# A change to a kernel

A Trainium2 kernel in Tile. Each change is traced through the code before it is run; then its result is given, and at the end why.

## The inputs

From the reference program:

~~~python
D_MODEL = 1024
BATCH = 1
SEQ = 2048
DEPTH = 1
DEC_BATCH = 1
DEC_SEQ = 64
PAST_LEN = 4096
CHUNK = 64
Q_BLOCK = 128
H_A = 4
DK_A = 64
DV_A = 2 * DK_A
W_A = H_A * DV_A
H_B = 4
DK_B = 128
DV_B = 128
W_B = H_B * DV_B
QK_A = H_A * 2 * DK_A
QK_B = H_B * DK_B
W_IN = 2 * QK_A + 2 * W_A + 2 * QK_B + 2 * W_B + 2 * D_MODEL
EPS = 1e-6
kernel_name = "hybrid_diffattn_retention_stream_step"
_drawn_inputs = setup_inputs
def setup_inputs(seed: int = 0) -> dict:
    key = jax.random.key(seed)
    ks = jax.random.split(key, 20)
    f32 = jnp.float32
    nrm = lambda k, shape: jax.random.normal(k, shape, f32)
    return {
        "x_prompt": nrm(ks[0], (BATCH, SEQ, D_MODEL)),
        "x_sample": nrm(ks[1], (DEC_BATCH, DEC_SEQ, D_MODEL)),
        "cache_k_diff": nrm(ks[2], (DEPTH, DEC_BATCH, PAST_LEN, H_A, 2, DK_A)),
        "cache_v_diff": nrm(ks[3], (DEPTH, DEC_BATCH, PAST_LEN, H_A, DV_A)),
        "state_ret": nrm(ks[4], (DEPTH, DEC_BATCH, H_B, DK_B, DV_B)),
        "norm_g": 1.0 + 0.02 * nrm(ks[5], (DEPTH, D_MODEL)),
        "w_in": nrm(ks[6], (DEPTH, D_MODEL, W_IN)) * D_MODEL ** -0.5,
        "b_gate": 0.01 * nrm(ks[7], (DEPTH, 2, D_MODEL)),
        "qn_g": 1.0 + 0.02 * nrm(ks[8], (DEPTH, DK_A)),
        "kn_g": 1.0 + 0.02 * nrm(ks[9], (DEPTH, DK_A)),
        "lam_q1": 0.1 * nrm(ks[10], (DEPTH, DK_A)),
        "lam_k1": 0.1 * nrm(ks[11], (DEPTH, DK_A)),
        "lam_q2": 0.1 * nrm(ks[12], (DEPTH, DK_A)),
        "lam_k2": 0.1 * nrm(ks[13], (DEPTH, DK_A)),
        "subln_g": 1.0 + 0.02 * nrm(ks[14], (DEPTH, DV_A)),
        "w_o_diff": nrm(ks[15], (DEPTH, W_A, D_MODEL)) * W_A ** -0.5,
        "w_o_ret": nrm(ks[16], (DEPTH, W_B, D_MODEL)) * W_B ** -0.5,
        "w_out": nrm(ks[17], (DEPTH, D_MODEL, D_MODEL)) * D_MODEL ** -0.5,
    }
def setup_inputs(seed=0):
    import zlib
    import numpy as np
    out = dict(_drawn_inputs(seed))
    spreads = {}
    factors = {'b_gate': 8.0, 'qn_g': 8.0, 'lam_q1': 8.0, 'lam_q2': 3.18, 'subln_g': 8.0}
    for name, (base, spread) in spreads.items():
        noise = np.random.default_rng([zlib.crc32(name.encode()), seed]).standard_normal(out[name].shape)
        drawn = base * np.exp(spread * noise) if base else spread * noise
        out[name] = __import__('jax').numpy.asarray(drawn.astype(out[name].dtype))
    for name, factor in factors.items():
        out[name] = (out[name] * factor).astype(out[name].dtype)
    return out
~~~

## The kernel

This version passes the check below. Parts that the changes do not touch are left out, as marked.

~~~python
from contextlib import ExitStack
import numpy as np
import concourse.bass as bass
import concourse.tile as tile
from concourse import mybir
F32 = mybir.dt.float32
F32R = mybir.dt.float32r
F16 = mybir.dt.float16
AF = mybir.ActivationFunctionType
ALU = mybir.AluOpType
AX = mybir.AxisListType
PSUM = bass.MemoryType.PSUM
T = 2048
NS = 64
TT = T + NS
D = 1024
KC = 8
PAST = 4096
EPS = 1e-6
SLOPES = [2.0 ** -2, 2.0 ** -4, 2.0 ** -6, 2.0 ** -8]
GAMMA = [1.0 - 2.0 ** (-5.0 - h) for h in range(4)]
KB_SCALE = 128.0 ** -0.5
GW = 264
FARW = 1920
NEAR0 = 384
ROWS = 10
BUFS = {"thi": 1, "tlo": 2, "ev": 3, "q": 2, "K": 4, "V": 4, "ath": 2, "atl": 2,
        "ws": 3, "w": 16, "r_o": 1, "r_sq": 1, "r_hi": 1, "r_lo": 1, "state": 1,
        "mm": 2, "s": 2, "at": 2, "pv": 1, "tp": 1,
        "oz": 7, "og": 8, "ga": 3, "gb": 3, "wst": 4, "mo": 4, "xr": 8, "cap": 6}
LAT = 250.0
SLACK = 400.0
PACE = 700.0
LATE = 1000.0
LAND = 2000.0
DMA_LAT = 2600.0
# ... lines 37 to 44 stand in the diff
HALVES = [[(a, 0, 0), (b, 0, 1), (b, 1, 0), (a, 1, 1)] for a, b in ((0, 1), (1, 0))]
class Res:
    def __init__(self, n):
        self.free = [0.0] * n
class Task:
    def __init__(self, gen, prio, seq):
        self.gen, self.prio, self.seq, self.wake = gen, prio, seq, 0.0
class Hybrid:
    def __init__(self, tc, ins, outs):
        self.tc = tc
        self.nc = tc.nc
        self.i = ins
        self.o = outs
        self.pe = self.act = self.dve = self.pool = self.dma = 0.0
        self.tasks = []
        self.seq = 0
        self.res = {k: Res(n) for k, n in BUFS.items()}
        self.res["row"] = Res(ROWS)
        self.live = {"z": 0, "w": 0, "r": 0}
        self.done = set()
    def spawn(self, gen, prio, zone=None):
        if zone:
            gen = self.counted(gen, zone)
            self.live[zone] += 1
        self.seq += 1
        self.tasks.append(Task(gen, prio, self.seq))
# ... lines 71 to 73 left out
    def loop(self):
        while self.tasks:
# ... lines 76 to 81 left out
            if best is None:
                self.pe = min(t.wake for t in self.tasks if not callable(t.wake))
                continue
# ... lines 85 to 98 left out
    def has(self, *tags):
        return all(self.res[t].free for t in tags)
# ... lines 101 to 108 left out
    def V(self, n, ready=0.0, rate=1.05):
        self.dve = max(self.dve, ready) + rate * n + 155
        return self.dve + LAT
# ... lines 112 to 118 left out
    def st(self, dst, src, nbytes=0):
# ... lines 120 to 143 left out
    def consts(self):
# ... lines 145 to 194 left out
        for _ in range(9):
# ... lines 196 to 198 left out
    def rsqrt_small(self, ms, n, ready):
# ... lines 200 to 211 left out
        for _ in range(3):
            self.tr = self.V(70, self.act)
        return y
    def xtiles(self, half):
        i = self.i
        t = [(i["x_prompt"][0, 1024 * half + 128 * j:1024 * half + 128 * j + 128, :], 128,
              j // 4, (j % 4) * 128) for j in range(8)]
        if half == 0:
            t.append((i["x_sample"][0], 64, 1, 512))
        return t
    def x_alloc(self, seg):
        xp = self.xp
        n = (512, 576)[seg]
        self.xh[seg] = xp.tile([128, KC, n], F32R, tag=f"xh{seg}", name=f"xh{seg}")
        self.xl[seg] = xp.tile([128, KC, n], F32R, tag=f"xl{seg}", name=f"xl{seg}")
    def x_prep(self):
        self.xq = []
        self.xin = []
        self.xfly = 0
        gn = tg = None
        yield from self.take("row")
        jk = self.row("xjk")
# ... lines 234 to 240 stand in the diff
            self.xq.append(None)
            tx = self.ld(xt, src, 4096 * r)
            if j == 0:
                yield from self.take("row")
                gz = self.row("gz")
                self.nc.vector.memset(gz[:, :512], 0.0)
                self.nc.gpsimd.memset(gz[:, 512:], 0.0)
                tg = self.ld(gz[0:1, :], self.i["norm_g"][0:1, :], 4096)
                self.ld(self.ident, self.i["c_ident"], 1 << 16)
                gn = [self.psum("s") for _ in range(2)]
                self.gz = (gz, tg)
            self.xin.append([xt, jk, gn, tx, tg, r, seg, col, left])
            yield self.pe
        yield lambda: left[0] == 0
        self.give("s", self.dve + LAT, 2)
        self.give("row", self.dve + LAT)
    def x_roots(self):
        nc = self.nc
        yield from self.take("row")
        self.dg = self.row("dg")
        for j in range(8):
            yield lambda: self.rooting < 2
# ... lines 263 to 268 left out
    def x_root(self, j, xt, t):
        nc = self.nc
        yield t
        st = self.sp.tile([128, 3], F32, tag="x_st", name="x_st")
# ... lines 273 to 291 left out
        self.rooted.append(t)
    def x_scaled(self):
        nc = self.nc
        for p in range(4):
            yield from self.take("row", 2)
            xT = [self.row("xT") for _ in range(2)]
# ... lines 298 to 323 left out
            self.xscaled.append((xT, t))
# ... lines 325 to 334 left out
                self.seg_free[seg] = None
                self.x_alloc(seg)
            yield t
            for k in range(2):
                for c in range(0, 4, 2):
                    ks = slice(4 * k + c, 4 * k + c + 2)
                    hi = self.xh[seg][:, ks, col:col + 256]
                    lo = self.xl[seg][:, ks, col:col + 256]
                    xk = xT[k][:, 256 * c:256 * c + 512].rearrange("p (c t) -> p c t", c=2)
                    nc.scalar.copy(hi, xk)
                    t2 = self.A(512, self.pe)
                    nc.vector.tensor_sub(lo, xk, hi.bitcast(F32))
                    t2 = self.V(612, t2)
                self.give("row", t2)
                yield self.act - PACE
            self.xt_ready += [t2, t2]
    def spread(self):
        gz, t = self.gz
        self.until(t)
        for k, ps in enumerate(self.xin[0][2]):
            yield from self.take("s")
# ... lines 356 to 362 stand in the diff
    def warm(self, n):
        ps = self.psum("at")
        for _ in range(n):
            self.nc.tensor.matmul(ps[:, 0:128], self.ones, self.ones, start=True, stop=True)
            self.P(512)
    def norm_sums(self, j):
        nc = self.nc
        xt, jk, gn, t, tg, r, seg, col, left = self.xin[j]
        st = self.sp.tile([128, 3], F32, tag="x_st", name="x_st")
        ss, ms, y = (st[:r, k:k + 1] for k in range(3))
        nc.scalar.activation(jk[:r], xt, AF.Square, accum_out=ss)
        self.xin[j] += [ss, ms, y, self.A(1024, max(self.pe, t), 190)]
    def norm_log(self, j):
        nc = self.nc
        ss, ms, y, t = self.xin[j][9:]
        nc.scalar.activation(y, ss, AF.Ln, scale=1.0 / D, bias=self.epst[:y.shape[0]])
        nc.scalar.activation(y, y, AF.Exp, scale=-0.5)
        self.A(1, 0, 100)
        self.xin[j].append(self.A(1, 0, 40))
    def norm_mean(self, j):
        ss, ms, y, t = self.xin[j][9:13]
        self.nc.vector.tensor_scalar(ms, ss, 1.0 / D, EPS, op0=ALU.mult, op1=ALU.add)
        self.V(100, t)
    def norm_root(self, j):
        nc = self.nc
        ss, ms, y, t, t2 = self.xin[j][9:]
        nc.vector.tensor_scalar(ms, y, y, ms, op0=ALU.mult, op1=ALU.mult)
        nc.vector.tensor_scalar(ms, ms, -0.5, 1.5, op0=ALU.mult, op1=ALU.add)
        nc.vector.tensor_scalar(y, y, ms, 128.0, op0=ALU.mult, op1=ALU.mult)
        for _ in range(3):
            self.V(60, t2)
    def norm_scale(self, j):
        xt, jk, gn, tx, tg, r, seg, col, left, ss, ms, y, t, t2 = self.xin[j]
        for k, g in enumerate(gn):
            sl = slice(512 * k, 512 * k + 512)
            self.nc.vector.scalar_tensor_tensor(out=xt[:, sl], in0=xt[:, sl], scalar=y, in1=g[:r],
# ... lines 399 to 405 stand in the diff
        for q in range(2):
            tag = "tp" if q == 0 else "pv"
            yield from self.take(tag)
            tp = self.psum(tag)
            for c in range(4):
                nc.tensor.transpose(tp[:, c * r:(c + 1) * r],
                                    xt[:, (4 * q + c) * 128:(4 * q + c + 1) * 128],
                                    self.ident[:r, :r])
                t = self.P(256)
            pv = tp[:, :4 * r].rearrange("p (c t) -> p c t", c=4)
            hi = self.xh[seg][:, 4 * q:4 * q + 4, col:col + r]
            lo = self.xl[seg][:, 4 * q:4 * q + 4, col:col + r]
            nc.scalar.copy(hi, pv)
            nc.vector.tensor_sub(lo, pv, hi.bitcast(F32))
            t2 = self.V(4 * r, self.A(4 * r, t))
            self.give(tag, t2)
            if r == 64:
# ... lines 423 to 430 stand in the diff
    def w_load(self):
        for half in range(2):
# ... lines 433 to 438 stand in the diff
                    pool = {"ws": self.wp, "ev": self.ep}.get(tag, self.ap)
                    if wide:
                        st = self.sb(pool, [128, 512], tag, "ws")
                        src = self.i["w_in"][0, 128 * q:128 * q + 128, c0:c0 + 512]
                    else:
                        st = self.sb(pool, [128, 2, 256], tag)
                        src = self.i["w_in"][0, 256 * q:256 * q + 256, c0:c0 + 256] \
                            .rearrange("(c p) n -> p c n", p=128)
                    t = self.ld(st, src, 1 << 18)
                    self.wst.append((st, t, tag))
                    self.wloads += 1
                    yield self.pe
# ... lines 451 to 457 stand in the diff
        u = q % 2 if shape[1:] == [2, 512] else 0
        if u == 0:
            for tag in tags:
                yield from self.take(tag)
            self.wroom = [self.sb(pool, shape, tag, n, F32R) for tag, n in zip(tags, ("wh", "wl"))]
        if not wide:
            return self.wroom, tags
        return [w[:, u] for w in self.wroom], tags if u == shape[1] - 1 else ()
    def w_split(self):
        yield lambda: self.opened
        while self.pieces:
            low = yield from self.w_piece(True)
            yield from low
    def w_piece(self, wait):
        wide, nw, q = self.pieces.pop(0)
        n = self.npiece = self.npiece + 1
        yield lambda: len(self.wst) > 0
        st, t, tag = self.wst.pop(0)
        (h, l), tags = yield from self.w_room(wide, nw, q)
        if wait and t > self.pe:
# ... lines 478 to 487 stand in the diff
            self.nc.gpsimd.tensor_sub(l, st, h.bitcast(F32))
            t = self.G(512, t)
        self.give(tag, t)
        if wide:
            self.wq.append((h, l, t, tags, th))
        else:
            self.wq.append((h[:, 0], l[:, 0], t, (), th))
            self.wq.append((h[:, 1], l[:, 1], t, tags, th))
        yield self.pe
    def w_unit(self, us, c):
        if len(us) <= c:
            yield lambda: len(self.wq) > 0
            us.append(self.wq.pop(0))
        u = us[c]
        if u[2] > self.pe:
            yield u[2]
        return u
    def mm_group(self, ps, n, us, wsl, x, wfirst, last, between=None):
        nc = self.nc
        seg, xsl = x
        if ps.shape[0] == 64:
            both = self.both
        for c in range(KC):
            a, b, _, tags, _ = yield from self.w_unit(us, c)
# ... lines 512 to 526 left out
            if c == KC - 1 and ps.shape[0] == 64:
                self.xs_left -= 1
                if self.xs_left == 0:
                    self.give("row", self.pe + LAT)
            if c % 2 and c < KC - 1:
                yield self.pe
                if between:
                    yield from between(c)
    def opening(self, fin):
        nc = self.nc
        tiles = self.xtiles(0)
        self.seg_free = [None, None]
        self.x_alloc(0)
        self.x_alloc(1)
        yield from self.take("row")
        self.xs = self.sb(self.ap, [128, KC, 128], "row", "xs", F32R)
        self.xs_left = 4
        us, low = [], []
        yield lambda: len(self.xin) > 0
        self.norm_sums(0)
        self.norm_log(0)
        self.norm_mean(0)
# ... lines 549 to 564 stand in the diff
        yield from self.take("mm")
# ... lines 566 to 571 stand in the diff
                self.norm_log(2)
                self.norm_mean(2)
                self.norm_root(2)
                continue
            if not us:
                assert len(self.wq) == KC
                us += [self.wq.pop(0) for _ in range(len(self.wq))]
            h, l, t, _, th = us[c]
            x, w = (xl if k == "X" else xh)[:, c, :128], l if k == "L" else h
            self.until(t if k == "L" else th)
            nc.tensor.matmul(ps, x, w, start=(k, c) == ("H", 0), stop=(k, c) == ("L", KC - 1))
            self.P(512)
            if k == "L":
                yield self.pe
        self.spawn(fin(ps, 128, 1, 0, self.pe + LAT), 0, "w")
        self.norm_scale(2)
        self.opened = True
        for j in range(1, 9):
            def between(c):
                if c == 1 and j + 2 < 9:
                    yield lambda: len(self.xin) > j + 2
                    self.norm_sums(j + 2)
                    self.norm_log(j + 2)
                if c == 3 and j + 1 < 9:
                    if j + 2 < 9:
                        self.norm_mean(j + 2)
                        self.norm_root(j + 2)
                    yield from self.x_tile(j + 1)
                    if j + 2 < 9:
                        self.norm_scale(j + 2)
            src, r, seg, col = tiles[j]
            yield from self.take("mm")
            ps = self.both = self.psum("mm")
            self.until(self.xt_ready[j])
            yield from self.mm_group(ps[:r], 512, us, slice(0, 512), (seg, slice(col, col + r)), False,
                                     j == 8, between)
# ... lines 608 to 614 stand in the diff
        tiles = self.xtiles(half)
        per, n = (1, 512) if wide else (2, 256)
        for j0 in range(0, len(tiles), per):
            group = tiles[j0:j0 + per]
            yield from self.take("mm")
            ps = self.psum("mm")
            for u, (src, r, seg, col) in enumerate(group):
                if fresh:
                    yield lambda: len(self.xt_ready) > j0 + u
                    yield self.xt_ready[j0 + u]
                self.both = ps[:, :n]
                yield from self.mm_group(ps[:r, n * u:n * u + n], n, us, slice(0, n),
                                         (seg, slice(col, col + r)), False, j0 + u == len(tiles) - 1)
                if u < len(group) - 1:
                    yield self.pe
            t0 = 1024 * half + 128 * j0 if j0 < 8 else T
            self.spawn_fin(fin, ps, r, n * len(group), len(group), t0)
            yield self.pe
# ... lines 633 to 639 stand in the diff
        self.nc.scalar.copy(up, ps)
        t = self.A(n, t)
        self.give("mm", t)
        yield t
        yield from self.take("tlo")
        dn = self.sb(self.ep, [128, 512], "tlo", "dn")[0:64, :n]
        t = self.ld(dn, up[64:128], 256 * n)
        yield t + 2000
        self.nc.vector.tensor_add(up[0:64], up[0:64], dn)
        t = self.V(n, t)
        self.give("tlo", t)
        yield from fin(up[0:64], 64, 1, t0, t, "ev")
    def rows_out(self, dst, src, nu, nbytes):
        if nu == 1:
            return self.st(dst, src, nbytes)
        return self.st(dst.rearrange("(u p) n -> p u n", u=nu), src.rearrange("p (u n) -> p u n", u=nu),
                       nu * nbytes)
    def fin_qk(self, which, g, nh=2):
        nc = self.nc
        ep = self.ep
        hs = slice(2 * g, 2 * g + nh)
        def fin(ps, r, nu, t0, t, bank="mm"):
# ... lines 662 to 737 left out
        def fin(ps, r, nu, t0, t, bank="mm"):
# ... lines 739 to 770 left out
        def fin(ps, r, nu, t0, t, bank="mm"):
# ... lines 772 to 780 left out
    def transposed(self, half, dst, d0, scale=None, grouped=True, final=False):
# ... lines 782 to 876 left out
    def load_head(self, half, h):
        ap = self.ap
        nu = half + 1
        ks = [[None] * nu for _ in range(2)]
        vs = [[None] * nu for _ in range(2)]
# ... lines 882 to 887 left out
                for j in range(2):
                    o = 64 * (j ^ c)
                    tk = self.ld(k[o:o + 64].bitcast(F32), self.kT[j][h, 64 * c:64 * c + 64, usl], 1 << 18)
                ks[c][u] = k
        for u in range(nu):
            usl = slice(1024 * u, 1024 * u + 1024)
            for j in range(2):
                yield from self.take("V")
                v = self.sb(ap, [128, 8, 128], "V", dt=F32R)
                tv = self.ld(v.bitcast(F32), self.vN[j][usl, 128 * h:128 * h + 128]
                             .rearrange("(t p) e -> p t e", p=128), 1 << 19)
                vs[j][u] = v
        self.heads.append((ks, vs, tk, tv))
    def load_q(self, h, p):
        t0 = 256 * p
        yield from self.take("q")
        q = self.sb(self.ap, [128, 4, 256], "q", dt=F32R)
        for j in range(2):
            qj = self.qT[j][h, :, t0:t0 + 256].rearrange("(c d) t -> d c t", c=2)
            for o in (0, 64):
                t = self.ld(q[o:o + 64, 2 * j:2 * j + 2].bitcast(F32), qj, 1 << 17)
# ... lines 909 to 924 stand in the diff
        if n <= 4:
            return [(0, nk)]
        if n > 8:
            m = [(0, 512), (512, 512)]
            return m + [(1024 + a, b) for a, b in self.chunks(nk - 1024)]
        last = 4 if n != 5 else 3
        return [(0, nk - 128 * last), (nk - 128 * last, 128 * last)]
    def attn_head(self, half, h):
        yield lambda: len(self.heads) > 0
        ks, vs, tk, tv = self.heads.pop(0)
        yield tk
        for p in range(4 * half, 4 * half + 4):
            yield lambda: len(self.qs) > 0
            q, tq = self.qs.pop(0)
            yield tq
            pair = {"n": 0, "rows": [None, None], "t": 0.0}
            for b in range(2):
                yield from self.qk_block(h, p, b, ks, q, pair)
            self.give("q", self.pe + LAT)
            self.spawn(self.at_pv(h, p, vs, tv, pair, p % 4 == 3), 1, "z")
        self.give("K", self.pe + LAT, 2 * (half + 1))
    def qk_block(self, h, p, b, ks, q, pair):
# ... lines 947 to 952 left out
        st = []
        for c in range(2):
            yield from self.take("row", nu)
            units = [self.row() for _ in range(nu)]
# ... lines 957 to 986 left out
            st.append((units, mx, t))
        self.spawn(self.softmax(st, nk, b, pair), 1, "z")
        yield self.pe
    def softmax(self, st, nk, b, pair):
# ... lines 991 to 994 left out
        for units, mx, t in st:
            us = [u[:, :min(1024, nk - 1024 * k)] for k, u in enumerate(units)]
            rows.append(us)
# ... lines 998 to 1004 left out
            ls.append(lp)
# ... lines 1006 to 1030 left out
    def at_pv(self, h, p, vs, tv, pair, last_pair):
# ... lines 1032 to 1039 left out
        done = [0.0]
        def mms(segs, ah, al, t2):
            if t2 > self.pe:
                yield t2
            for kt, s0, n in segs:
# ... lines 1045 to 1049 left out
                for _ in range(3):
                    done[0] = self.P(256)
            self.give("ath", done[0])
            self.give("atl", done[0])
            yield self.pe
        todo = None
        for kp in range(nkt // 2):
# ... lines 1057 to 1061 left out
            for kt in (2 * kp, 2 * kp + 1):
                s0 = w
                for b in range(2):
                    if last and b == 0 and kt == nkt - 1:
                        continue
# ... lines 1067 to 1070 left out
                segs.append((kt, s0, w - s0))
# ... lines 1072 to 1090 left out
        t = done[0]
# ... lines 1092 to 1095 left out
    def sample_attn(self):
# ... lines 1097 to 1106 left out
        for h in range(4):
# ... lines 1108 to 1119 left out
            units = [self.row() for _ in range(4)]
            both = [self.row("both") for _ in range(2)]
            tail = tails[:, 128 * (h % 2):128 * (h % 2) + 64]
            accs = sp.tile([128, 16], F32, tag="s_acc", name="s_acc", bufs=3)
            def mms(m, n, kh, kl, t):
# ... lines 1125 to 1130 left out
                for _ in range(3):
# ... lines 1132 to 1188 left out
            for m in range(8):
                u = units[m // 2][:, (m % 2) * 512:(m % 2) * 512 + 512]
                nc.scalar.activation(u, u, AF.Exp, bias=mx[:, m:m + 1], scale=-1.0, accum_out=lp[:, m:m + 1])
                te.append(self.A(512, t, 114))
# ... lines 1193 to 1198 left out
        yield lambda: self.n_spv == 4
# ... lines 1200 to 1211 left out
    def s_loader(self):
        self.vhl = []
        self.spawn(self.v_split(), 0, "z")
        for h in range(4):
            for m in range(8):
# ... lines 1217 to 1219 left out
                self.kns.append((kn, t))
                yield self.pe
            for m in (0, 4, 1, 5, 2, 6, 3, 7, 8):
# ... lines 1223 to 1229 left out
                self.vcs.append((vc, t))
                yield self.pe
    def v_split(self):
        nc = self.nc
        for m in 4 * [*range(9)]:
# ... lines 1235 to 1239 left out
            v = self.sb(self.ap, [128, 4, 2, 128], "V", "vhl", F32R)
# ... lines 1241 to 1247 left out
            self.vhl.append((v, t))
    def s_move(self, dst, src, t, moved):
        yield t
        moved.append(self.ld(dst, src, 1 << 18))
    def sample_pv(self, h, units, both, tail, tt, te, lp, oall, moved):
# ... lines 1253 to 1261 left out
        for _ in range(3):
# ... lines 1263 to 1265 left out
        ps = self.psum("s")
# ... lines 1267 to 1273 left out
        for _ in range(3):
# ... lines 1275 to 1279 left out
        for k in range(2):
# ... lines 1281 to 1287 left out
            tb.append(self.V(1134))
# ... lines 1289 to 1291 left out
        tb.append(self.V(64))
        yield from self.take("pv")
        pv = self.psum("pv")[:, :256]
        done = [0.0]
        def mms(m, nt, r, parts):
            for a, tag, t in parts:
# ... lines 1298 to 1300 left out
                for k in range(nt):
                    nc.tensor.matmul(pv, a[:r, 128 * k:128 * k + 128], v[:r, k].rearrange("p s e -> p (s e)"),
                                     start=m == 0 and k == 0 and tag == "ath", stop=m == 4)
                    done[0] = self.P(256)
                self.give(tag, done[0])
                self.give("V", done[0])
                yield self.pe
        todo = None
        for m in range(5):
# ... lines 1310 to 1324 left out
            for k, tag in enumerate(tags):
# ... lines 1326 to 1333 left out
                parts.append((a, tag, t2))
# ... lines 1335 to 1340 left out
        t = done[0]
# ... lines 1342 to 1349 left out
        self.n_spv += 1
# ... lines 1351 to 1356 left out
    def ret_block(self, k, t0, r, first):
# ... lines 1358 to 1370 left out
        if not first:
# ... lines 1372 to 1407 left out
        for h in range(4):
            oh = op[:, 128 * h:128 * h + 128]
            nc.tensor.matmul(oh, sm[:, h, :], vb[:, 128 * h:128 * h + 128], start=True, stop=first)
            to = self.P(512)
            if not first:
# ... lines 1413 to 1415 left out
        if first:
# ... lines 1417 to 1517 left out
    def load_wout(self):
# ... lines 1519 to 1523 left out
        for name, ps, k in (("b11", b11, 0), ("b21", b21, 0), ("t1", z, 0), ("t2", z, 1), ("t4", x, 0), ("t3", x, 1)):
            self.wb[name] = [p[:, k] for p in ps]
        for ct in range(4):
            for half in range(2):
                sl = slice(256 * half, 256 * half + 256)
                yield from self.take("wst", 3)
                st = [self.sb(pool, [128, 2, 256], "wst") for _ in range(3)]
# ... lines 1531 to 1576 left out
    def out_prep(self):
        pa = self.z3
        for br, name in enumerate(("w_o_diff", "w_o_ret")):
            for kp in range(2):
                h, l = (self.z3w.tile([128, 2, 1024], F32R, tag=f"{name}{n}{kp}", name=f"{name}{n}{kp}") for n in "hl")
                self.wo[br].append((h, l, {}))
# ... lines 1583 to 1602 left out
        yield lambda: all(self.ogs.values())
# ... lines 1604 to 1606 left out
    def y_load(self):
        for g in range(8):
# ... lines 1609 to 1612 left out
            for k, tag in enumerate(tags):
                yield from self.take(tag)
                a.append(self.sb(self.z4 if g % 2 else self.z3, [128, 2 * GW], tag, "ma")[:, :512])
                kh = 4 * (k % 2)
                t = self.ld(a[-1].rearrange("p (c t) -> p c t", c=4), self.mT[g, k // 2, :, kh:kh + 4, :], 1 << 18)
            self.ma.append((a, t, tags))
    def og_fin(self, on, z, t, og):
# ... lines 1620 to 1642 left out
        og.append((h, l, t))
# ... lines 1644 to 1660 left out
    def m_tile(self, g, br, ct, second, og):
# ... lines 1662 to 1666 left out
        ps = self.psum(tag)[:, :GW]
        for kt in range(4):
# ... lines 1669 to 1672 left out
            if u == 0 and len(og) == kp:
                yield lambda: self.ogs[g, br, kp]
                og.append(self.ogs[g, br, kp][0])
# ... lines 1676 to 1682 left out
            for _ in range(3):
# ... lines 1684 to 1714 left out
    def y_sums(self, g, a, t, tags):
# ... lines 1716 to 1720 left out
        s1, s2 = (self.sb(self.z3, [128, 2 * GW], "oz", "msum")[:, :512] for _ in range(2))
# ... lines 1722 to 1746 left out
    def y_split(self, g, a):
# ... lines 1748 to 1756 left out
        self.ya[g].append((h, l, t))
# ... lines 1758 to 1771 left out
    def y_quad(self, g):
        nc = self.nc
        q = {"g": g}
        for k, (bank, b, need, done) in enumerate(SEVEN):
            first = need is None
            if first:
# ... lines 1778 to 1783 left out
            yield lambda: len(self.ya[g]) > k
            h, l, t = self.ya[g][k]
            if t > self.pe:
                yield t
            ps = q[bank]
            wh, wl = self.wb[b]
            split = (g, k) == (7, 6)
            for ct in range(4):
                csl = slice(128 * ct, 128 * ct + 128)
                if b in self.wlast:
                    tw = self.wlast[b]
                    yield lambda: ct in tw
                    if tw[ct] > self.pe:
                        yield tw[ct]
                if split:
                    continue
                nc.tensor.matmul(ps, h[:, csl], wh[:, ct], start=first and ct == 0, stop=False, skip_group_check=True)
                nc.tensor.matmul(ps, h[:, csl], wl[:, ct], start=False, stop=False, skip_group_check=True)
                nc.tensor.matmul(ps, l[:, csl], wh[:, ct], start=False, stop=k > 3 and ct == 3, skip_group_check=True)
                for _ in range(3):
                    t = self.P(512)
# ... lines 1805 to 1810 stand in the diff
                        csl = slice(128 * ct, 128 * ct + 128)
                        for a, w in ((h, wh), (h, wl), (l, wh)):
# ... lines 1813 to 1819 stand in the diff
            self.spawn(getattr(self, done)(q, ps, bank, t), 0)
            yield self.pe
    def y_p1(self, q, ps, bank, t):
        nc = self.nc
        yield from self.take("cap")
        yield t
        q["p1"] = s1 = self.sb(self.z5, [128, 512], "cap")
        nc.scalar.copy(s1, ps)
        q["s1"] = t = self.A(512, t)
        yield lambda: q["g"] in self.xr
        xr, tx = self.xr[q["g"]]
        yield max(t, tx)
        nc.gpsimd.tensor_add(xr["21"], xr["21"], s1)
        q["x21"] = t = self.G(512, self.pe)
        yield lambda: "c1" in q
        self.give("cap", max(t, q["c1"]))
    def y_p6(self, q, ps, bank, t):
        nc = self.nc
        yield lambda: "s1" in q
        yield from self.take("cap")
        yield max(t, q["s1"])
# ... lines 1841 to 1847 left out
        q["x12"] = t = self.G(512, self.pe)
# ... lines 1849 to 1855 left out
        yield max(t, q["s1"])
        c1 = self.sb(self.z5, [128, 512], "cap")
        nc.vector.tensor_add(c1, ps, q["p1"])
        q["c1"] = t = self.V(512, t)
        yield lambda: "p5" in q
        nc.vector.tensor_add(c1, q["at"], c1)
        q["c22"] = t = self.V(512, max(t, q["p5"]))
        yield lambda: q["g"] in self.xr
        xr, tx = self.xr[q["g"]]
        yield max(t, tx)
        nc.gpsimd.tensor_add(xr["22"], xr["22"], c1)
        t = self.G(512, self.pe)
        self.give("cap", t)
        yield from self.y_out(q, 1, 1, t)
    def y_p2(self, q, ps, bank, t):
        yield lambda: q["g"] in self.xr
        yield from self.y_add(q, 0, 0, ps, bank, max(t, self.xr[q["g"]][1]))
    def y_p4(self, q, ps, bank, t):
        yield lambda: "x21" in q
        yield from self.y_add(q, 1, 0, ps, bank, max(t, q["x21"]))
    def y_p3(self, q, ps, bank, t):
# ... lines 1877 to 1887 stand in the diff
        yield t
        x = self.xr[q["g"]][0][f"{a + 1}{n + 1}"]
        self.nc.vector.tensor_add(x, ps, x)
        t = self.V(512, t)
        self.give(bank, t)
        yield from self.y_out(q, a, n, t)
    def y_out(self, q, a, n, t):
        yield t
        t0 = 256 * q["g"] + 128 * a
        x = self.xr[q["g"]][0][f"{a + 1}{n + 1}"]
        t = self.st(self.o["y_prompt"][0, t0:t0 + 128, 512 * n:512 * n + 512], x, 1 << 18)
        q["out"] = max(q.get("out", 0), t)
        q["left"] = q.get("left", 4) - 1
        if q["left"] == 0:
            self.give("xr", q["out"], 4)
    def sample_split(self):
        nc = self.nc
        h, l = (self.ms[:, :, k] for k in range(2))
        nc.scalar.copy(h, self.msf)
        t = self.A(512, max(self.pe, self.msn))
        yield t
        nc.vector.tensor_sub(l, self.msf, h.bitcast(F32))
        self.t_ms = self.V(612, t)
    def y_sample(self):
        nc = self.nc
        yield lambda: all(len(w) == 4 for w in self.wlast.values())
# ... lines 1914 to 1961 left out
        self.spawn(self.x_rest(), 1)
        self.spawn(self.load_last(), 1)
        yield lambda: self.wout_left == 0
        if self.wready > self.pe:
            yield self.wready
        for g in range(8):
            if g == 5:
                self.spawn(self.sample_split(), 2)
            if g == 7:
                yield from self.y_sample()
            yield from self.y_quad(g)
    def w_stream(self):
        self.wq = []
        qa, ka, va, za, qb, kb, vb, zb, ga, gb = range(0, 5120, 512)
        gb = 5120
        fva = [(va + 256 * g, lambda half, g=g, f=f: self.natural(half, self.fin_va(g), f))
               for g in range(2) for f in (True, False)]
        fva, fva0 = fva[1::2], fva[0]
        fk = [(ka + 256 * g, lambda half, g=g: self.natural(half, self.fin_qk("k", g))) for g in range(2)]
        fq = [(qa + 256 * g, lambda half, g=g: self.natural(half, self.fin_qk("q", g))) for g in range(2)]
        m0, m1 = (None, "kqv0"), (None, "kqv1")
# ... lines 1983 to 1989 stand in the diff
                seq.append((base + 256 * g, lambda half, dst=dst, g=g, sc=sc:
                            self.transposed(half, dst, 2 * g, sc, False)))
        seq.append((None, "ret"))
        for base, dst, n in ((za, self.zaT, 2), (zb, self.zbT, 2), (ga, self.gaT, 4), (gb, self.gbT, 4)):
            for g in range(n):
                fin = base == gb and g == n - 1
                seq.append((base + 256 * g, lambda half, dst=dst, g=g, fin=fin:
                            self.transposed(half, dst, 2 * g, final=fin)))
        seqs = [f + seq for f in first]
        self.order = [[(c[0], len(c) > 2) for c in q if c[0] is not None] for q in seqs]
        self.xh, self.xl = [None, None], [None, None]
        self.pieces, nw = [], 0
        for c0, wide in self.order[0] + self.order[1]:
# ... lines 2003 to 2008 stand in the diff
        self.spawn(self.x_prep(), 0, "w")
        self.spawn(self.w_load(), 0, "w")
        self.spawn(self.w_split(), 0, "w")
        for half in range(2):
            for k, (c0, f, *_) in enumerate(seqs[half]):
                if c0 is None:
                    self.spawn(self.mark(f"{f}{half}"), 0)
                else:
                    yield from f(half)
                if half == 0 and k == len(seqs[0]) - 4:
                    self.xt_ready, self.rooted, self.rooting = [], [], 0
                    self.spawn(self.x_roots(), 1, "w")
                    self.spawn(self.x_scaled(), 1, "w")
                    self.spawn(self.x_split(), 1, "w")
        yield lambda: self.live["w"] == 0
        self.z2.close()
        self.z4 = self.es.enter_context(self.tc.tile_pool(name="p3b", bufs=1))
        self.msf = self.z4.tile([128, 8, 64], F32, tag="msf", name="msf")
        self.spawn(self.out_stream(), 8)
    def mark(self, name):
# ... lines 2029 to 2037 stand in the diff
            self.spawn(self.h_loader(half), 0, "z")
            self.spawn(self.q_loader(half), 0, "z")
            for h in range(4):
                yield from self.attn_head(half, h)
                if half == 1 and h in RETB:
                    yield lambda: "ret1" in self.done
                    yield self.marks["ret1"] + 6000
                    yield from self.ret_some(*RETB[h])
            if half == 0:
                self.n_spv = 0
                yield from self.sample_attn()
                yield lambda: "ret0" in self.done and len(self.xscaled) == 4
                yield self.marks["ret0"] + 6000
                yield from self.ret_sample()
                yield from self.ret_some(0, 8)
        yield lambda: self.live["r"] == 0
        yield self.t_state
        self.st(self.o["ret_prompt"][0, 0].rearrange("h d e -> d h e"),
                self.state.rearrange("p (h e) -> p h e", h=4), 1 << 18)
        yield lambda: self.live["z"] == 0
        self.z1.close()
# ... lines 2059 to 2065 left out
    def run(self):
# ... lines 2067 to 2091 left out
        self.ya = [[] for _ in range(8)]
        ET = mybir.EngineType
        with tc.manual_schedule(engines=MANUAL(ET)):
# ... lines 2095 to 2101 left out
            self.warm(8)
# ... lines 2103 to 2112 left out
def ORD(va0, va, k, q, m0, m1):
    return [va0, k[0], q[0], m0, va[1], k[1], q[1], m1]
# ... lines 2115 to 2144 left out
def kernel(**inputs):
# ... lines 2146 to 2162 left out
    return tuple(r.results[0][f"out_{n}_dram"] for n, _ in _OUTS)
~~~

## The check

Each version is built for the chip and then run in the instruction-level simulator with its race detector on. The run must end, and the outputs must be finite and agree with the reference within bounds. A version can fail by a data race, a semaphore race, a deadlock, NaN or inf, wrong values, a read of memory that it has not written, or a refusal by the build. The simulator fills memory that was never written with NaN and refuses most reads of bytes that still belong to an earlier tile. Tile gives a tile its slot at its first write; tiles of one tag take their slots in the order in which the code first writes them, while other ready work may be reordered; a deadlock over slots is found when the kernel is built.

## Change 1, to the kernel above

~~~diff
--- before.py
+++ after.py
@@ -37,8 +37,8 @@
 QUANT = 6
 XFLY = 3
 STAGE = ["ws", "ws", "ws", "ath", "ath", "atl", "atl", "ev"]
-OPENING = [(k[0], int(k[1])) for k in ("H0 X0 H1 X1 H2 X2 L0 H3 X3 L1 H4 X4 L2 T1 H5 X5 L3 H6 X6 L4 "
-                                       "H7 X7 L5 L6 L7").split()]
+OPENING = [(k[0], int(k[1])) for k in ("H0 H1 W1 X0 X1 L0 L1 W1 H2 X2 H3 X3 H4 X4 L2 T1 H5 X5 L3 "
+                                       "L4 H6 X6 H7 X7 L5 L6 L7").split()]
 SEVEN = [("mm", "b11", None, "y_p1"), ("s", "t2", None, "y_p6"), ("at", "t1", None, "y_p5"),
          ("s", "t3", "u2", "y_p7"), ("mm", "b21", "s1", "y_p2"), ("s", "t4", "c1", "y_p4"),
          ("at", "b22", "c22", "y_p3")]
@@ -234,7 +234,7 @@
         tiles = self.xtiles(0)
         left = [len(tiles)]
         for j, (src, r, seg, col) in enumerate(tiles):
-            yield lambda: self.xfly < XFLY and (j < 2 or self.wloads >= 8)
+            yield lambda: self.xfly < XFLY and self.wloads >= (0, 2, 8)[min(j, 2)]
             self.xfly += 1
             yield from self.take("row")
             xt = self.row("xt")[:r]
@@ -356,7 +356,7 @@
             self.nc.tensor.matmul(ps, self.ones, gz[:, 512 * k:512 * k + 512], start=True, stop=True)
             t = self.P(2048)
         self.give("row", t)
-        self.warm(2)
+        self.warm(3)
         self.xin[0][4] = t
     def until(self, t):
         self.pe = max(self.pe, t)
@@ -399,7 +399,7 @@
                                                 op0=ALU.mult, op1=ALU.mult)
         self.xq[j] = (xt, self.V(1300, max(t2, self.xin[0][4])), r, seg, col)
         left[0] -= 1
-    def x_tile(self, j, mid=None):
+    def x_tile(self, j):
         nc = self.nc
         xt, t, r, seg, col = self.xq[j]
         self.until(t)
@@ -423,8 +423,6 @@
                 for k, part in enumerate((hi, lo)):
                     nc.gpsimd.tensor_copy(self.xs[:, 4 * q:4 * q + 4, 64 * k:64 * k + 64], part)
                     t2 = self.G(256, t2)
-            if q == 0 and mid:
-                yield from mid()
         self.give("row", t)
         self.xfly -= 1
         self.xt_ready.append(t2)
@@ -433,6 +431,8 @@
             for c0, wide in self.order[half]:
                 for q in range(8 if wide else 4):
                     tag = STAGE[q] if self.wloads < 8 else "ws"
+                    if self.wloads == 2:
+                        yield lambda: len(self.xin) > 1
                     if self.wloads == 8:
                         yield lambda: len(self.xt_ready) > 4
                     yield from self.take(tag)
@@ -451,7 +451,9 @@
     def w_room(self, wide, nw, q):
         if not wide:
             tags, pool, shape = ("w", "w"), self.wp, [128, 2, 256]
-        elif nw in (0, 2):
+        elif nw in (0, 2, 4):
+            if nw == 4:
+                yield lambda: self.n_spv == 4
             tags, pool, shape = ("K", "V"), self.ap, [128, 2, 512]
         else:
             tags, pool, shape = ("w", "w"), self.wp, [128, 1, 512]
@@ -478,10 +480,10 @@
             yield t
         self.nc.scalar.copy(h, st)
         th = self.A(512, max(self.pe, t))
-        return self.w_low(wide, n, st, h, l, th, tag, tags)
-    def w_low(self, wide, n, st, h, l, t, tag, tags):
+        return self.w_low(wide, n in (5, 7, 8) or not wide and nw == 6 and q % 2, st, h, l, th, tag, tags)
+    def w_low(self, wide, vector, st, h, l, t, tag, tags):
         th = t
-        if n in (5, 7, 8):
+        if vector:
             self.nc.vector.tensor_sub(l, st, h.bitcast(F32))
             t = self.V(512, t)
         else:
@@ -549,16 +551,20 @@
         self.norm_root(0)
         yield from self.spread()
         self.norm_scale(0)
+        for _ in range(2):
+            low.append((yield from self.w_piece(False)))
+        for g in low:
+            yield from g
+        yield from self.x_tile(0)
+        self.warm(3)
         yield lambda: len(self.xin) > 1
         self.norm_sums(1)
+        self.norm_log(1)
         self.norm_mean(1)
-        def first():
-            yield from (yield from self.w_piece(False))
-        yield from self.x_tile(0, first)
-        self.norm_log(1)
         self.norm_root(1)
         self.norm_scale(1)
-        for _ in range(7):
+        low = []
+        for _ in range(6):
             low.append((yield from self.w_piece(False)))
         for g in low:
             yield from g
@@ -566,6 +572,9 @@
         ps = self.psum("mm")
         xh, xl = self.xh[0], self.xl[0]
         for k, c in OPENING:
+            if k == "W":
+                self.warm(c)
+                continue
             if k == "T":
                 yield from self.x_tile(1)
                 self.norm_sums(2)
@@ -608,7 +617,7 @@
             self.spawn_fin(fin, ps, r, 512, 1, 128 * j if j < 8 else T)
             yield self.pe
     def natural(self, half, fin, fresh=False, wide=False):
-        if fresh and wide:
+        if fresh and wide and half == 0:
             yield from self.opening(fin)
             return
         us = []
@@ -633,7 +642,11 @@
     def spawn_fin(self, fin, ps, r, n, nu, t0):
         t = self.pe + LAT
         done = fin(ps[:r, :n], r, nu, t0, t) if r == 128 else self.halves(ps[:, :n], n, t, fin, t0)
-        self.spawn(done, 0, "w")
+        self.spawn(self.finish(done, len(self.fins)), 0, "w")
+        self.fins.append(False)
+    def finish(self, done, k):
+        yield from done
+        self.fins[k] = True
     def halves(self, ps, n, t, fin, t0):
         yield from self.take("ev")
         up = self.sb(self.ep, [128, 512], "ev", "up")[:, :n]
@@ -909,16 +922,17 @@
         self.qs.append((q, t))
     def q_loader(self, half):
         for h in range(4):
-            yield from self.head_in(half, h)
+            yield from self.head_in(half, h, ("kqv{}0", "q{}1"))
             for p in range(4 * half, 4 * half + 4):
                 yield from self.load_q(h, p)
-    def head_in(self, half, h):
-        k = f"kqv{h // 2}{half}"
+    def head_in(self, half, h, names):
+        k = names[half].format(h // 2)
         yield lambda: k in self.done
+        yield lambda: all(self.fins[:self.before[k]])
         yield self.marks[k] + 9000
     def h_loader(self, half):
         for h in range(4):
-            yield from self.head_in(half, h)
+            yield from self.head_in(half, h, ("kqv{}0", "kv1"))
             yield from self.load_head(half, h)
     def chunks(self, nk):
         n = nk // 128
@@ -1805,6 +1819,7 @@
                 if ct < 3:
                     yield self.pe
             if split:
+                yield lambda: "x12" in q
                 for u in range(2):
                     cols = slice(256 * u, 256 * u + 256)
                     for ct in range(4):
@@ -1813,7 +1828,7 @@
                             nc.tensor.matmul(ps[:, cols], a[:, csl], w[:, ct, cols], start=False,
                                              stop=w is wh and a is l and ct == 3, skip_group_check=True)
                             t = self.P(256)
-                    self.spawn(self.y_last(q, ps, t, cols), 0)
+                    self.y_last(q, ps, t, cols)
                     yield self.pe
                 return
             self.give("og", t, 2)
@@ -1877,11 +1892,9 @@
         yield lambda: "x12" in q
         yield from self.y_add(q, 0, 1, ps, bank, max(t, q["x12"]))
     def y_last(self, q, ps, t, cols):
-        yield lambda: "x12" in q
-        yield max(t, q["x12"])
         x = self.xr[q["g"]][0]["12"]
         self.nc.vector.tensor_add(x[:, cols], ps[:, cols], x[:, cols])
-        yield self.V(256, max(t, self.pe))
+        self.V(256, max(t, q["x12"]))
         t0 = 256 * q["g"]
         self.st(self.o["y_prompt"][0, t0:t0 + 128, 512 + cols.start:512 + cols.stop], x[:, cols], 1 << 17)
     def y_add(self, q, a, n, ps, bank, t):
@@ -1983,7 +1996,7 @@
         wva = (va, lambda half: self.natural(half, self.fin_va(0, 4), True, True), True)
         wk = (ka, lambda half: self.natural(half, self.fin_qk("k", 0, 4), False, True), True)
         wq = (qa, lambda half: self.natural(half, self.fin_qk("q", 0, 4), False, True), True)
-        first = ([wva, wk, wq, m0, m1], ORD(fva0, fva, fk, fq, m0, m1))
+        first = ([wva, wk, wq, m0, m1], [wva, wk, (None, "kv"), fq[0], (None, "q0"), fq[1], (None, "q1")])
         seq = [(vb, lambda half: self.natural(half, self.fin_vb(), False, True), True)]
         for base, dst, n, sc in ((qb, self.qbT, 2, None), (kb, self.kbT, 2, KB_SCALE)):
             for g in range(n):
@@ -2003,6 +2016,8 @@
             self.pieces += [(wide, nw, q) for q in range(8 if wide else 4)]
             nw += wide
         self.npiece = 0
+        self.n_spv = 0
+        self.fins, self.before = [], {}
         self.opened = False
         self.wst = []
         self.wloads = 0
@@ -2029,9 +2044,10 @@
         yield lambda: True
         self.done.add(name)
         self.marks[name] = self.pe
+        self.before[name] = len(self.fins)
     def z_stream(self):
         for half in range(2):
-            yield lambda: f"kqv0{half}" in self.done
+            yield lambda: ("kqv00", "kv1")[half] in self.done
             if half == 0:
                 self.attn_tables()
             self.heads, self.qs = [], []
~~~

### Trace

1. Hunks in order.
- `OPENING`: reordered, with two `W1` tokens (PSUM tag `at`).
- `x_prep`: gate `wloads >= (0, 2, 8)[min(j, 2)]`.
- `spread`: `warm(3)`.
- `x_tile`: `mid` removed.
- `w_load`: waits for `len(self.xin) > 1` when `wloads == 2`.
- `w_room`: wide `nw == 4` moves to tags `K`, `V`, behind `n_spv == 4`.
- `w_piece`/`w_low`: choice of DVE or Pool for the low half.
- `opening`: two pieces, `x_tile(0)`, `warm(3)`, then norm 1 and six pieces; a `W` branch.
- `natural`: `opening` only for half 0.
- `spawn_fin`/`finish`: list `fins`.
- `head_in` and the loaders: new mark names and a gate on `fins`.
- `y_quad`/`y_last`: `y_last` becomes a plain call after a wait for `x12`.
- `w_stream`: half 1 becomes wide va, wide k, `kv`, two q groups; new fields.
- `mark`, `z_stream`: `before`, and start on `kv1`.

2. `OPENING`, by count. H, X and L each still occur once for 0 to 7. `start` is `("H", 0)`, the first token; `stop` is `("L", 7)`, the last. `W1` parses to `("W", 1)` and `continue`s before `us[c]` is touched.

Does the warm matmul disturb the open group? It writes `self.psum("at")`, another tile and so another bank. The Trainium skill's PSUM page says `first_mm` clears only the 2 KiB bank that holds the output, over the written quadrants, so the partial sum in `mm` keeps its bits. `warm` does not `take("at")`, but the z stream waits for `kqv00`, which comes after the opening. Two slots serve successive write-only tiles, all written by PE. No conflict is visible.

3. Can `x_prep` and `w_load` wait on each other? j=0 needs `wloads >= 0` and runs, so `xin` has 1 entry. `w_load` loads q=0 and q=1, making `wloads` 2, then waits for `len(xin) > 1`. x_prep j=1 needs `wloads >= 2`, true; `xfly` is 1, below 3; it appends, so `xin` has 2. `w_load` resumes to 8, and j=2 then passes. Rows in use are `xjk`, `xt0`, `gz`, `xs` and `xt1`, 5 of 10. The opening's first two `w_piece` calls need only loads 0 and 1. Closed by the `(0, 2, 8)` tuple.

4. Opening, by hand. `xin[0]` has 9 entries; `norm_sums` makes 13, `norm_log` 14. For j=1 the order is now sums, log, mean, root: `norm_log` unpacks `[9:]` as 4, `norm_mean` uses `[9:13]`, `norm_root` unpacks 5. Correct.

Pieces: 2 then `low = []` then 6, so `wq` holds 8 at `assert len(self.wq) == KC`. `w_split` still waits for `self.opened`. With `u = q % 2`, four K tiles and four V tiles are taken, exactly `"K": 4, "V": 4`. K tiles are first written by the ACT copies, V tiles by the low subtractions, each in order of q.

5. Does `norm_sums(2)` find `xin[2]`? No wait precedes it after `T`, as before. x_prep j=2 becomes runnable once the eighth load is made, which the eighth `w_piece` requires. After that come six yields of the `low` generators and the yields after L0, L1 and L2. The scheduler's choice (lines 76 to 81) is left out; the number of opportunities is sound on what is printed.

6. `nw` values. Half 0 has va, k, q, vb wide at 0, 1, 2, 3, then narrow at 4. Half 1 has va at 4, k at 5, narrow q at 6, vb wide at 6, narrow at 7. Narrow `nw == 4` leaves `w_room` by the first branch, so only wide va of half 1 waits. `not wide and nw == 6` is exactly the two q groups. Their DVE `tensor_sub` takes `st` and `h`, both SBUF tiles of all 128 partitions, so the quadrant hazard of the skill's VectorE page does not arise.

7. Is the `n_spv == 4` wait a cycle? `w_split` stops there, and PE's w stream stops in half 1. `n_spv` rises in `sample_pv`, reached from `z_stream` half 0, which needs `kqv00` and `kqv10`, both half-0 marks. `sample_attn` comes before z's wait for `ret0`, itself a half-0 mark. Half-0 pieces are ahead in `pieces`, so none is behind the block. The row holders `x_scaled` and `x_split` run as their own tasks; lines 325 to 334 hold their gate and are left out.

`w_load` may hold all three `ws` slots meanwhile. Whether the sample loader uses `ws` is in lines 1217 to 1229, left out; `V` is visible for `vhl`. No cycle can be shown.

8. Can K and V then be exhausted? By `n_spv == 4`, attention of half 0 has given `K` after each head, and `V` is given in `mms`. `take` guards any remainder. The va tiles occupy 4 and 4. Half-1 `load_head` needs 4 and 4 too, but waits for `kv1`, marked after wide va and k are issued, the units being released at the last tile. `z_stream` sets `n_spv = 0` again before `sample_attn`, so it cannot erase a count. Shape `[128, 2, 512]` in F32R is 4096 bytes, the size already used at nw 0 and 2; no growth.

Wide k at nw 5 takes 8 × 2 = 16 `w` slots, equal to `"w": 16`, as at nw 1 and 3.

9. Marks. `f"{f}{half}"` gives `kv1`, `q01`, `q11`. `head_in` forms `"q{}1".format(h // 2)`, `q01` or `q11`, and `"kv1"` unchanged. q group 0 covers heads 0 and 1, group 1 heads 2 and 3. Wide k and va cover all four heads.

Could K or Q be read from DRAM before its writes are issued? `all(self.fins[:self.before[k]])` requires every counted finisher before the mark to have run to the end; `mark` sets `done`, `marks` and `before` with no yield between. The opening's first finisher, spawned directly, is not in `fins`. It belongs to va tile 0, with all of wide k and q plus 9000 ns of slack behind it. That is the weakest spot of this gate, and it has the old protection.

10. `natural` in half 1: `fresh and wide and half == 0` is false, so `per, n = 1, 512`, 8 tiles of 128 rows. First trip `xt_ready[0]`, middle `[4]`, last `[7]`; `x_split` appends two per pair, so 8. `fin_va(0, 4)` gets `nu = 1`, as in the opening, with `t0 = 1024 + 128 * j0`.

11. `y_last`. At g=7, k=6 PE's task waits for `"x12" in q`. That is set by `y_p6`, spawned at k=1, whose visible needs (`s1`, `cap`, `xr[7]`) come from earlier steps. The Pool add to `x12` is issued before the DVE add that reads it, so tile tracking orders them. The DVE read of columns 0:256 against PE's writes of 256:512 shares one bank; the Tile bank tracker serializes the two engines. Columns are disjoint and all matmuls have `start=False`, so sums survive.

12. Weighing. Counts, marks, slots and unpacking all close. The riskiest new access is the wide half-1 va weights in K and V during the attention stream, closed by `yield lambda: self.n_spv == 4` with `take`. The residual risk is a slot cycle through unprinted sample tags, or an unprinted user of the dropped marks `kqv01` and `kqv11`. The forecast is a pass.

Verdict before the run: it passes the check (chance of passing: 79 in 100).

### Result

The version passed the check. It also gave the right result on a Trainium2 chip.

## Why change 1 passed

A near version produced NaN or inf:

~~~text
NonfiniteError: kT0_59 has 8192 nan elements, 12.5%
~~~

From that version to this one:

~~~diff
--- before.py
+++ after.py
@@ -481,8 +481,8 @@
         self.nc.scalar.copy(h, st)
         th = self.A(512, max(self.pe, t))
-        return self.w_low(wide, n, st, h, l, th, tag, tags)
-    def w_low(self, wide, n, st, h, l, t, tag, tags):
+        return self.w_low(wide, n in (5, 7, 8) or not wide and nw == 6 and q % 2, st, h, l, th, tag, tags)
+    def w_low(self, wide, vector, st, h, l, t, tag, tags):
         th = t
-        if n in (5, 7, 8):
+        if vector:
             self.nc.vector.tensor_sub(l, st, h.bitcast(F32))
             t = self.V(512, t)
@@ -643,5 +643,9 @@
         t = self.pe + LAT
         done = fin(ps[:r, :n], r, nu, t0, t) if r == 128 else self.halves(ps[:, :n], n, t, fin, t0)
-        self.spawn(done, 0, "w")
+        self.spawn(self.finish(done, len(self.fins)), 0, "w")
+        self.fins.append(False)
+    def finish(self, done, k):
+        yield from done
+        self.fins[k] = True
     def halves(self, ps, n, t, fin, t0):
         yield from self.take("ev")
@@ -925,4 +929,5 @@
         k = names[half].format(h // 2)
         yield lambda: k in self.done
+        yield lambda: all(self.fins[:self.before[k]])
         yield self.marks[k] + 9000
     def h_loader(self, half):
@@ -1815,4 +1820,5 @@
                     yield self.pe
             if split:
+                yield lambda: "x12" in q
                 for u in range(2):
                     cols = slice(256 * u, 256 * u + 256)
@@ -1823,5 +1829,5 @@
                                              stop=w is wh and a is l and ct == 3, skip_group_check=True)
                             t = self.P(256)
-                    self.spawn(self.y_last(q, ps, t, cols), 0)
+                    self.y_last(q, ps, t, cols)
                     yield self.pe
                 return
@@ -1887,9 +1893,7 @@
         yield from self.y_add(q, 0, 1, ps, bank, max(t, q["x12"]))
     def y_last(self, q, ps, t, cols):
-        yield lambda: "x12" in q
-        yield max(t, q["x12"])
         x = self.xr[q["g"]][0]["12"]
         self.nc.vector.tensor_add(x[:, cols], ps[:, cols], x[:, cols])
-        yield self.V(256, max(t, self.pe))
+        self.V(256, max(t, q["x12"]))
         t0 = 256 * q["g"]
         self.st(self.o["y_prompt"][0, t0:t0 + 128, 512 + cols.start:512 + cols.stop], x[:, cols], 1 << 17)
@@ -2014,4 +2018,5 @@
         self.npiece = 0
         self.n_spv = 0
+        self.fins, self.before = [], {}
         self.opened = False
         self.wst = []
@@ -2040,4 +2045,5 @@
         self.done.add(name)
         self.marks[name] = self.pe
+        self.before[name] = len(self.fins)
     def z_stream(self):
         for half in range(2):
~~~

The easiest place to break was the DRAM round trip of K. `fin_qk` finishers run as spawned tasks, while `load_head` reads `self.kT[j][h, ...]`. In half 1 the mark `kv` now follows wide k directly, so the last k finisher may not yet have issued its store when `kv1` is set.

The near version waited only for `k in self.done` and `yield self.marks[k] + 9000`, a modelled time that does not wait for any finisher. Its message fits: a read of 64 rows by 1024 columns is 65536 elements, and 8192 is 64 times 128, one token tile, 12.5%. Likely this was the last k tile of half 1; the message does not name half or tile. A load issued before its store has no earlier write to depend on, so it read unwritten NaN.

The passing version holds through `yield lambda: all(self.fins[:self.before[k]])`: `finish` sets `self.fins[k] = True` only after the finisher has ended, and `mark` stores the count. The other lines that differ, in `w_low` and `y_last`, do not touch `kT`. The rule, that the store must be issued before the load for tracking to order them, comes from the code and the message.

The kernel before the change had the same timed wait, but its marks `kqv0` and `kqv1` stood after a q group, whose matmuls gave the k finishers time. The near version's result on a chip: not run.

The trace in hindsight. The forecast was right. Step 9 decided it: it asked whether K could be read before its writes were issued and closed that with the `fins` line, which is what the near run shows.

Step 12 ranked the K and V weight slots as riskiest, though no run shown broke there. Steps 5, 7 and 11 rested partly on left-out lines: the scheduler's choice, the sample loader's tags and the body of `y_p6`. Step 9 also takes it from left-out lines that the body of `fin_qk` issues its store to `kT` before it ends. In step 8, the release of `V` by `at_pv` is also unprinted; only the `mms` of `sample_pv` shows it.

The pass settles the doubts about a slot cycle and about users of `kqv01` and `kqv11`.

To carry over. When a reordered weight stream moves a mark to just after the group that produces a DRAM scratch tensor, check that the loader waits for the spawned finishers to have issued their stores, not only for a modelled time after the mark.
